# A change to a kernel

A Trainium2 kernel in raw Bass. Each change is traced through the code before it is run; then its result is given, and at the end why.

## The inputs

From the reference program:

~~~python
D_MODEL = 1024
BATCH = 1
SEQ = 256
DEPTH = 2
N_MIXERS = 2
N_CONV_LAYERS = (DEPTH + 1) // 2
N_ATTN_LAYERS = DEPTH // 2
D_FF = 2816
CONV_WIDTH = 3
HEAD_DIM = 64
N_HEADS = D_MODEL // HEAD_DIM
DILATION_GROUPS = ((128, 1), (512, 4), (2048, 16))
N_GROUPS = len(DILATION_GROUPS)
BLOCK = 128
N_BUCKETS = 32
MAX_EXACT = N_BUCKETS // 2
MAX_DISTANCE = 2048
RMS_EPS = 1e-6
NEG_INF = -1e30
DEPTH_2 = 1
RET_HEADS = 4
RET_DK = 128
RET_DV = D_MODEL // RET_HEADS
GDN_HEADS = 4
GDN_DK = 128
GDN_DV = D_MODEL // GDN_HEADS
CHUNK = 64
CONV_K = 4
N_GROUPS_2 = 4
EXPERTS_PER_GROUP = 4
TOP_K = 2
D_FF_EXPERT = 512
ROPE_BASE = 10000.0
NORM_EPS = 1e-6
L2_EPS = 1e-6
N_MOD = 6
RET_QK = RET_HEADS * RET_DK
RET_V = RET_HEADS * RET_DV
GDN_QK = GDN_HEADS * GDN_DK
GDN_V = GDN_HEADS * GDN_DV
IN_WIDTHS = (RET_QK, RET_QK, RET_V, RET_V, GDN_QK, GDN_QK, GDN_V, GDN_V, GDN_HEADS, GDN_HEADS, D_MODEL, D_MODEL)
D_IN = sum(IN_WIDTHS)
F32 = jnp.float32
_drawn_inputs = setup_inputs
def setup_inputs(seed=0):
    out = dict(first_inputs(seed))
    for name, value in second_inputs(seed + 1).items():
        if name != "x":
            out[name + "_2"] = value
    return out
def setup_inputs(seed=0):
    import zlib
    import numpy as np
    out = dict(_drawn_inputs(seed))
    spreads = {}
    factors = {'attn_q_gain': 7.848,
     'attn_k_gain': 7.566,
     'mod_b_2': 4.138,
     'norm_mix_w_2': 8.0,
     'gdn_a_log_2': 4.455,
     'gdn_dt_bias_2': 3.543,
     'gdn_norm_w_2': 8.0,
     'norm_ffn_w_2': 8.0,
     'b_group_2': 8.0,
     'b_router_2': 33.427}
    for name, (base, spread) in spreads.items():
        noise = np.random.default_rng([zlib.crc32(name.encode()), seed]).standard_normal(out[name].shape)
        drawn = base * np.exp(spread * noise) if base else spread * noise
        out[name] = jnp.asarray(drawn.astype(out[name].dtype))
    for name, factor in factors.items():
        out[name] = (out[name] * factor).astype(out[name].dtype)
    return out
~~~

## The kernel

This version passes the check below. Parts that the changes do not touch are left out, as marked.

~~~python
from contextlib import ExitStack
import numpy as np
import concourse.bass as bass
from concourse import mybir
F32 = mybir.dt.float32
F32R = mybir.dt.float32r
ALU = mybir.AluOpType
ACT = mybir.ActivationFunctionType
AX_X = mybir.AxisListType.X
P = 128
T = 256
TT = T // P
D = 1024
KT = D // P
# ... lines 15 to 17 left out
EXPERTS, D_EXP = 16, 512
N_MOE = EXPERTS * D_EXP // STEP_F
GROUPS, EPG = 4, 4
HEADS, DH = 16, 64
ATT_G = 3
DILATION = ((128, 1), (512, 4), (2048, 16))
BUCKETS = 32
RH, DK, DV = 4, 128, 256
# ... lines 26 to 51 left out
N_COLS = _at
RQ, RK, RV, RG, GQKV, GZ, GA, GATE_A, GATE_B = 0, 512, 1024, 2048, 3072, 5120, 6144, 6152, 7176
D_IN = 8200
CHUNKS = (("rq", RQ), ("rk", RK), ("rv0", RV), ("rv1", RV + 512),
# ... lines 56 to 61 stand in the diff
    with ExitStack() as ctx:
        sems = {}
        ORDER = {
            "mix_scalar": (("gd_abs", 1), ("gd_exp", 2), ("gd_beta", 1), ("ret_qkT", 4), ("ret_ss", 8), ("ret_rms", 1), ("gd_tok0", 4),
# ... lines 66 to 82 left out
        def S(name):
            name = COUNTER.get(name, name)
            if name not in sems:
                sems[name] = ctx.enter_context(nc.semaphore(name))
            return sems[name]
        def sb(name, shape, dt=F32, scope=ctx):
            return scope.enter_context(nc.sbuf_tensor(name, shape, dt))
# ... lines 90 to 96 left out
        xn = w16[:, 0:TT * D].rearrange("p (t d) -> p t d", t=TT)
        val = w16[:, TT * D:2 * TT * D].rearrange("p (k t) -> p k t", k=KT)
        cols = sb("cols", [P, N_COLS])
# ... lines 100 to 105 stand in the diff
        modcol = sb("modcol", [P, 4, KT])
        cs = sb("cs", [P, KT])
        amix = sb("amix", [P, 2, KT])
        ps = ctx.enter_context(nc.psum_tensor("ps", [P, 8, 512], F32))
        GU = [(0, 1), (2, 3)]
        ACC = [4, 5, 6, 7]
        bias_vec = nc.dram_tensor("bias_by_distance", (ATT_G * HEADS, P, DIST), F32, kind="Internal")
# ... lines 113 to 119 left out
        with ExitStack() as sc:
            rows_a, rows_b = sb("rows_a", [P, P], F32, sc), sb("rows_b", [P, P], F32, sc)
            FM = ffn_memory(sc, "ffn")
            onehot = sb("onehot", [BUCKETS, DIST], F32, sc)
            relb = sb("relb", [BUCKETS, ATT_G * HEADS], F32, sc)
            bmask = sb("bmask", [ATT_G * HEADS, DIST], F32, sc)
            bvec = sb("bvec", [ATT_G * HEADS, DIST], F32, sc)
# ... lines 127 to 136 left out
        with ExitStack() as sc:
            qT = sb("qT", [P, ATT_G, KT, T], F32, sc)
            kT = sb("kT", [P, ATT_G, KT, T], F32, sc)
            vt = sb("vt", [P, ATT_G, TT, D], F32, sc)
# ... lines 141 to 145 left out
            with ExitStack() as s2:
                bt = [sb(f"bt{i}", [P, ATT_G, T], F32, s2) for i in range(2)]
                prob = [[sb(f"prob{t}{i}", [P, ATT_G * P * (t + 1)], F32, s2) for i in range(2)] for t in range(TT)]
                probT = [sb("probT0", [P, ATT_G * P], F32, s2), sb("probT1", [P, ATT_G * T], F32, s2)]
                amax = sb("amax", [P, 2 * TT], F32, s2)
                namax = sb("namax", [P, 2 * TT], F32, s2)
                asum = sb("asum", [P, TT, HEADS], F32, s2)
                arec = sb("arec", [P, TT, HEADS], F32, s2)
        part = [w16[:, i * 1024:i * 1024 + 1024].rearrange("p (t n) -> p t n", t=TT) for i in range(4)]
        stage, sqr, qnorm = part[0:2], part[2], [part[3], qnorm1]
        att_o = xn
        gate_row = sb("gate_row", [P, 2, D])
        with ExitStack() as sc:
# ... lines 159 to 161 left out
            mod_acc3 = sb("modacc3", [P, 4, 512], F32, sc)
            modb_row = sb("modb_row", [1, 2, D], F32, sc)
# ... lines 164 to 236 left out
            nc.vector.tensor_tensor(lo[u % SPLIT][:, :], raw[u % RAW][:, :], hi[u % SPLIT][:, :].bitcast(F32),
                                    ALU.subtract).then_inc(S("lo_ready"), 1)
        def pe_wait_unit(pe, u, it=None, per=0):
# ... lines 240 to 245 stand in the diff
            return nc.tensor.matmul(dst, w_lo, x_hi, start=False, stop=stop, skip_group_check=True)
        def out_unit(pe, u, o_hi, o_lo, k0, first, last, it=None, per=0):
            pe_wait_unit(pe, u, it, per)
            w_hi = hi[u % SPLIT][:, :].rearrange("p (k n) -> p k n", k=2)
            w_lo = lo[u % SPLIT][:, :].rearrange("p (k n) -> p k n", k=2)
            order = [(k, t) for t in range(TT) for k in range(2)] if last else [(k, t) for k in range(2) for t in range(TT)]
            for k, t in order:
                for n in range(2):
                    ts, ns = slice(t * P, t * P + P), slice(n * 512, n * 512 + 512)
                    last_mm = product(ps[:, ACC[2 * t + n], :], o_hi[:, k0 + k, ts], o_lo[:, k0 + k, ts],
                                      w_hi[:, k, ns], w_lo[:, k, ns], first and k == 0, last and k == 1)
                if last and (k, t) == (1, 0):
                    last_mm.then_inc(S("acc_tile0"), 1)
            last_mm.then_inc(S("pair_used"), 1)
        def tok_unit(pe, u, half, banks, turn=None):
# ... lines 261 to 263 left out
            for k in range(4):
                kk = 4 * half + k
                wait_pair(pe, turn, kk)
                for t in range(TT):
                    ts = slice(t * P, t * P + P)
                    last = product(ps[:, banks[t], :], xT_hi[:, kk, ts], xT_lo[:, kk, ts], w_hi[:, k, :],
                                   w_lo[:, k, :], kk == 0, kk == KT - 1)
            last.then_inc(S("pair_used"), 1)
        def feat_unit(pe, u, bank, turn=None):
# ... lines 273 to 275 left out
            for k in range(KT):
                wait_pair(pe, turn, k)
                for f in range(2):
                    fs = slice(f * P, f * P + P)
                    last = product(ps[:, bank, f * T:f * T + T], w_hi[:, k, fs], w_lo[:, k, fs], xT_hi[:, k, :],
                                   xT_lo[:, k, :], k == 0 and f == 0, k == KT - 1)
            last.then_inc(S("pair_used"), 1)
        def halves_k(u, src, nk):
# ... lines 284 to 295 stand in the diff
        def norm_dve(dve, n):
            for t in range(TT):
                dve.wait_ge(S("norm_rms"), 2 * n + t + 1)
                nc.vector.reciprocal(rstd[:, t:t + 1], rms[:, t:t + 1]).then_inc(S("norm_rstd"), 1)
                dve.wait_ge(S("norm_rstd"), 2 * n + t + 1)
                nc.vector.tensor_scalar(xn[:, t, :], h[:, t, :], rstd[:, t:t + 1], None, ALU.mult).then_inc(S("norm_x"), 1)
        def turn_pe(pe, n, src, ready, counts):
            for t in range(TT):
                pe.wait_ge(S(ready), AT.get(ready, 0) + counts[t])
                for k in range(KT):
                    ins = nc.tensor.transpose(ps[:, k // 2, (k % 2) * T + t * P:(k % 2) * T + t * P + P],
                                              src[:, t, k * P:k * P + P], ident[:, :])
# ... lines 308 to 339 left out
        def ffn_loop(eng, f, step):
            for i in range(f.peel):
                step(i, None)
            with eng.Fori(0, f.loops) as it:
                for b in range(2):
                    step(f.peel + b, it)
        def ffn_sp(sp, f, w_in, w_out, mod_src=None, mod_ring=None, mod_n=0):
            def in_src(i, it, half, part):
                ks = slice(4 * half, 4 * half + 4)
                if f.experts:
                    e = i // 2 if it is None else bass.ds(it + i // 2, 1)
                    src = w_in[part].rearrange("e (k p) f -> p e k f", p=P)
# ... lines 352 to 356 left out
                c = part * D_FF + i * STEP_F
# ... lines 358 to 371 left out
            def step(i, it):
# ... lines 373 to 384 left out
            ffn_loop(sp, f, step)
            load_out(f.n - 1, None)
        def ffn_act(act, f):
            m = f.mem
            def step(i, it):
# ... lines 390 to 406 left out
            ffn_loop(act, f, step)
            hidden(f.n - 1, None)
            round_unit(act, f.out(f.n - 1))
        def ffn_dve(dve, f, mod_ring=None, mod_part=None, mod_acc=None, mod_n=0):
            m = f.mem
            def modulation(i, it):
                b = i - f.peel
                dve.wait_ge(S(f"mod_loaded{b}"), it * 32 + (mod_n * 128 + 32))
                for k in range(4):
# ... lines 416 to 423 left out
                    else:
                        dst = mod_part[:, :] if kk < KT - 1 else mod_acc[:, bass.ds(it, 1), :].rearrange("p a n -> p (a n)")
                        ins = nc.vector.scalar_tensor_tensor(dst, src, cs[:, kk:kk + 1], mod_part[:, :], ALU.mult, ALU.add)
                    ins.then_inc(S("mod_sum" if k < 3 else f"mod_free{b}"), 1)
            def step(i, it):
# ... lines 429 to 435 left out
            def hidden(j, it):
# ... lines 437 to 442 left out
                if f.experts:
# ... lines 444 to 447 left out
                    wv = combB[:, e, :].to_broadcast([P, 2, T])
# ... lines 449 to 456 left out
            ffn_loop(dve, f, step)
            hidden(f.n - 1, None)
            split_unit(dve, f.out(f.n - 1))
        def ffn_pe(pe, f, turn=None):
            m = f.mem
            def step(i, it):
# ... lines 463 to 466 left out
                for half in range(2):
# ... lines 468 to 471 left out
                    for k in range(4):
                        kk = 4 * half + k
                        wait_pair(pe, turn if i == 0 else None, kk)
                        for g in range(2):
                            for ft in range(2):
                                cs_ = slice(g * 256 + ft * P, g * 256 + ft * P + P)
                                last = product(ps[:, GU[b][g], ft * T:ft * T + T], w_hi[:, k, cs_], w_lo[:, k, cs_],
                                               xT_hi[:, kk, :], xT_lo[:, kk, :], kk == 0 and ft == 0, kk == KT - 1)
                    last.then_inc(S("pair_used"), 1)
# ... lines 481 to 486 left out
            ffn_loop(pe, f, step)
# ... lines 488 to 495 left out
        def add_to_h(dve, last_unit, factor):
            for t in range(TT):
                wait_acc(dve, last_unit, t)
                for n in range(2):
                    hs = h[:, t, n * 512:n * 512 + 512]
                    ins = nc.vector.scalar_tensor_tensor(hs, ps[:, ACC[2 * t + n], :], factor, hs, ALU.mult, ALU.add)
# ... lines 502 to 507 left out
        def mod_cols_pe(pe, n):
            pe.wait_ge(S("mod_free1"), 4 * (n + 1))
            for v in range(2):
                for k in range(KT):
                    c = v * 256 + (k % 2) * P
                    last = nc.tensor.matmul(ps[:, 0, v * KT + k:v * KT + k + 1], mod_acc[:, k // 2, c:c + P], ones[:, 0:1],
                                            start=(v == 0 and k == 0), stop=True, skip_group_check=True)
            last.then_inc(S("mod_turned"), 1)
        def mod_cols_dve(dve, n):
            dve.wait_ge(S("mod_turned"), n + 1)
            for v in range(2):
                b = COL["modb"] + MOD_PAIR[n][v] * KT
                nc.vector.tensor_tensor(modcol[:, 2 * n + v, :], ps[:, 0, v * KT:v * KT + KT], cols[:, b:b + KT],
                                        ALU.add).then_inc(S("mod_cols"), 1)
            dve.wait_ge(S("mod_cols"), 2 * n + 2)
            b = COL[("nmix2", "nffn2")[n]]
            nc.vector.scalar_tensor_tensor(amix[:, n, :], modcol[:, 2 * n + 1, :], 1.0, cols[:, b:b + KT], ALU.add,
                                           ALU.mult).then_inc(S("mod_scale"), 1)
        def gates_sp(sp):
            sp.wait_ge(S("h_ready"), 10)
            for v in range(2):
# ... lines 529 to 541 stand in the diff
                nc.scalar.activation(gate_row[:, :, c * 256:c * 256 + 256], ps[:, c, :].rearrange("p (v n) -> p v n", v=2),
                                     ACT.Copy).then_inc(S("gate_row"), 1)
        def add_gated(dve, last_unit, v, tmp, n):
            dve.wait_ge(S("gate_row"), 4)
            for t in range(TT):
# ... lines 547 to 551 left out
                nc.vector.tensor_tensor(h[:, t, :], h[:, t, :], tmp[:, t, :], ALU.add).then_inc(S("h_ready"), 1)
# ... lines 553 to 566 left out
        CB = [(4, 5, 6), (0, 1, 2)]
        def conv_sp(sp):
            src = a["conv_w_in"].rearrange("o (k p) n -> p (o k) n", p=P)
            for i in range(4):
                for part in range(3):
                    u = U0["conv"] + 3 * i + part
                    c = part * D + i * 256
                    load_unit(sp, u, halves_k(u, src[:, :, c:c + 256], KT))
            out_sp(sp, U0["conv_out"], a["conv_w_out"].rearrange("o k n -> (o k) n"))
        def conv_pe(pe, n):
            for i in range(4):
                if i >= 2:
                    pe.wait_ge(S("conv_y"), i - 1)
                for part in range(3):
                    feat_unit(pe, U0["conv"] + 3 * i + part, CB[i % 2][part], n if i == part == 0 else None)
# ... lines 582 to 585 left out
        def conv_act(act):
# ... lines 587 to 592 left out
            for i in range(4):
                for part in range(3):
                    round_unit(act, U0["conv"] + 3 * i + part)
                    if i and part == 1:
# ... lines 597 to 601 left out
        def conv_dve(dve):
            nc.vector.memset(vpad[:, :, 0:2], 0.0).then_inc(S("conv_pad"), 1)
            dve.wait_ge(S("conv_pad"), 1)
            def mix(i):
                wait_used(dve, U0["conv"] + 3 * i + 2)
                dve.wait_ge(S("conv_c"), i + 1)
                bank = ps[:, CB[i % 2][2], :].rearrange("p (f t) -> p f t", f=2)
                nc.vector.tensor_tensor(vpad[:, :, 2:T + 2], c_sb[:, :, :], bank, ALU.mult).then_inc(S("conv_v"), 1)
                dve.wait_ge(S("conv_v"), i + 1)
                for lag in range(CONV_TAPS):
                    if lag:
                        dve.wait_ge(S("conv_lag"), 6 * i + 2 * lag)
                    for f in range(2):
# ... lines 615 to 618 left out
                        else:
                            ins = nc.vector.scalar_tensor_tensor(cacc[:, f, :], v, w, cacc[:, f, :], ALU.mult, ALU.add)
                        ins.then_inc(S("conv_lag"), 1)
                dve.wait_ge(S("conv_lag"), 6 * i + 6)
                bank = ps[:, CB[i % 2][0], :].rearrange("p (f t) -> p f t", f=2)
                nc.vector.tensor_tensor(yval[:, :, :], cacc[:, :, :], bank, ALU.mult).then_inc(S("conv_y"), 1)
# ... lines 625 to 629 left out
            for i in range(4):
                for part in range(3):
                    split_unit(dve, U0["conv"] + 3 * i + part)
                    if i and part == 1:
# ... lines 634 to 639 left out
        NCH = 6 * ATT_G
# ... lines 641 to 644 left out
        def att_sp(sp):
            src = a["attn_w_qkv"].rearrange("o (k p) n -> p (o k) n", p=P)
            for ch in range(NCH):
                for half in range(2):
# ... lines 649 to 660 stand in the diff
        def bias_dve(dve):
            dve.wait_ge(S("bias_mm"), 1)
# ... lines 663 to 669 stand in the diff
                if hd >= 2:
                    pool.wait_ge(S("att_logit"), 2 * (hd - 1))
                src = bass.AP(bias_vec, hd * P * DIST + P - 1, [[DIST - 1, P], [HEADS * P * DIST, ATT_G], [1, T]])
                pool.dma_start(bt[hd % 2][:, :, :], src).then_inc(S(f"bias_tile{hd % 2}"), 16)
        def att_pe(pe, n):
            def turn(ch):
# ... lines 676 to 679 left out
                for pr in range(4):
                    for t in range(TT):
                        last = nc.tensor.transpose(ps[:, 4 + 2 * (q % 2) + pr // 2, (pr % 2) * T + t * P:(pr % 2) * T + t * P + P],
                                                   qnorm[q % 2][:, t, pr * P:pr * P + P], ident[:, :])
                last.then_inc(S("qk_turned"), 1)
            for ch in range(NCH):
                if ch >= 2:
                    pe.wait_ge(S("qkv_copy"), 2 * (ch - 1))
                for half in range(2):
                    tok_unit(pe, U0["att"] + 2 * ch + half, half, (2 * (ch % 2), 2 * (ch % 2) + 1), None if ch else n)
# ... lines 690 to 695 stand in the diff
                hd, t = s // 2, s % 2
                r, pr, w = (hd % 2) * DH, hd // 2, P * (t + 1)
                if s >= 2:
                    pe.wait_ge(S("att_logit"), s - 1)
                for g in range(ATT_G):
                    c = g * w
                    last = nc.tensor.matmul(ps[:, LOG[t] + c // 512, c % 512:c % 512 + w], qT[r:r + DH, g, pr, t * P:t * P + P],
                                            kT[r:r + DH, g, pr, 0:w], start=True, stop=True, skip_group_check=True)
                last.then_inc(S("att_score"), 1)
            def turn_probs(s):
# ... lines 706 to 709 left out
                for c in range(ATT_G * (t + 1)):
                    last = nc.tensor.transpose(ps[:, PT[t] + c // 4, (c % 4) * P:(c % 4) * P + P], prob[t][s // 2 % 2][:, c * P:c * P + P], ident[:, :])
                last.then_inc(S("att_turned"), 1)
            def values(s):
# ... lines 714 to 718 left out
                for g in range(ATT_G):
                    for b in range(nb):
                        c = g * nb + b
                        last = nc.tensor.matmul(ps[:, O[t], (hd % 8) * DH:(hd % 8) * DH + DH], probT[t][:, c * P:c * P + P],
                                                vt[:, g, b, hd * DH:hd * DH + DH], start=(c == 0), stop=(c == ATT_G * nb - 1),
                                                skip_group_check=True)
# ... lines 725 to 730 stand in the diff
                turn_probs(s)
# ... lines 732 to 738 stand in the diff
                u = U0["att"] + 2 * ch
                wait_used(act, u + 1)
                g, c = ch // 6, ch % 6
# ... lines 742 to 747 left out
                if is_qk(ch):
# ... lines 749 to 753 left out
                    nc.scalar.activation(hrms[:, :], hss[:, :], ACT.Sqrt, bias=eps[:, 0:1], scale=1.0 / DH).then_inc(S("qk_rms"), 1)
# ... lines 755 to 767 left out
            for s in range(2 * HEADS):
                hd, t = s // 2, s % 2
                if s + 1 < 2 * HEADS:
                    exp(s + 1)
                if t == 0:
# ... lines 773 to 775 left out
                    nc.scalar.activation(probT[0][:, :], ps[:, 5, 0:ATT_G * P], ACT.Copy).then_inc(S("att_probT0"), 1)
            turn_act(act, n + 1, None, None)
            out_act(act, U0["att_out"])
        def att_dve(dve, n):
            def norm(ch):
# ... lines 781 to 784 left out
                nc.vector.tensor_reduce(hss[:, :], sqr[:, :, :].rearrange("p t (h d) -> p (t h) d", d=DH), AX_X,
                                        ALU.add).then_inc(S("qk_ss"), 1)
# ... lines 787 to 791 left out
                nc.vector.tensor_tensor(qnorm[q % 2][:, :, :].rearrange("p t (h d) -> p (t h) d", d=DH),
                                        stage[q % 2][:, :, :].rearrange("p t (h d) -> p (t h) d", d=DH),
                                        hrstd[:, :].rearrange("p (h o) -> p h o", o=1).to_broadcast([P, TT * 8, DH]),
# ... lines 795 to 812 left out
            def logits(s):
# ... lines 814 to 819 left out
                src = ps[:, 0:2, :].rearrange("p b n -> p (b n)")[:, 0:ATT_G * T] if t else ps[:, 2, 0:ATT_G * P]
                nc.vector.tensor_tensor_reduce(prob[t][hd % 2][:, :].rearrange("p (g w) -> p g w", g=ATT_G),
                                               src.rearrange("p (g w) -> p g w", g=ATT_G), bt[hd % 2][:, :, T - w:T],
                                               1.0, -3.0e38, ALU.add, ALU.max, amax[:, s % 4:s % 4 + 1]).then_inc(S("att_logit"), 1)
                dve.wait_ge(S("att_logit"), s + 1)
                nc.vector.tensor_scalar(namax[:, s % 4:s % 4 + 1], amax[:, s % 4:s % 4 + 1], -1.0, None, ALU.mult).then_inc(S("att_nmax"), 1)
            def half_out(hf):
# ... lines 827 to 830 left out
                for t in range(TT):
                    ins = nc.vector.tensor_tensor(att_o[:, t, hf * 512:hf * 512 + 512].rearrange("p (h d) -> p h d", d=DH),
                                                  ps[:, 6 + t, :].rearrange("p (h d) -> p h d", d=DH),
                                                  arec[:, t, hs].rearrange("p (h o) -> p h o", o=1).to_broadcast([P, 8, DH]), ALU.mult)
# ... lines 835 to 837 left out
            for s in range(2 * HEADS):
                if s + 2 < 2 * HEADS:
                    logits(s + 2)
                if s % 2:
# ... lines 842 to 844 left out
                    nc.vector.tensor_copy(probT[1][:, :], ps[:, 3:5, :].rearrange("p b n -> p (b n)")[:, 0:ATT_G * T]).then_inc(S("att_probT1"), 1)
                if s == HEADS:
# ... lines 847 to 857 left out
        def spread(x, n):
            k = x.shape[-1]
            return x.rearrange("p (k o) -> p k o", o=1).to_broadcast([P, k, n])
        def mix_sp(sp):
# ... lines 862 to 865 left out
            for c, (_, col) in enumerate(CHUNKS):
# ... lines 867 to 871 left out
        def mix_pool(pool):
            pool.wait_ge(S("h_ready"), 12)
            pool.wait_ge(S("gate_sum"), 1)
            loads = ((wab[:, :, :], a["w_in"].rearrange("o (k p) n -> p (o k) n", p=P)[:, :, GA:GA + 8]),
                     (cossin[:, :, :, :], a["cossin"]), (dtab[:, :, :], a["ret_decay"]), (tri[:, :], a["tri"]),
                     (incl[:, :], a["incl"]), (lev1[:, :], a["lev1"]), (levT[:, :, :], a["levT"]),
                     (gnw[:, :], a["gdn_norm_w"].to_broadcast([P, DV])),
                     (row(ALOG, 4), a["gdn_a_log"].to_broadcast([P, 4])),
                     (row(DTB, 4), a["gdn_dt_bias"].to_broadcast([P, 4])))
# ... lines 881 to 884 left out
            for lv in range(1, LEVELS):
                for t in range(TT):
# ... lines 887 to 891 left out
                    nc.gpsimd.tensor_tensor(lvl[lv % 2][:, t, :, :], amatT[:, t, :, :],
                                            levT[:, lv:lv + 1, :].to_broadcast([P, RH, P]), ALU.mult).then_inc(S("gd_lvl"), 1)
# ... lines 894 to 896 left out
        def mix_proj_pe(pe, n):
            pe.wait_ge(S("wab_lo"), 1)
            for t in range(TT):
                for k in range(KT):
                    wait_pair(pe, None if t else n, k)
                    ts = slice(t * P, t * P + P)
                    last = product(ps[:, 4, t * 8:t * 8 + 8], xT_hi[:, k, ts], xT_lo[:, k, ts], wab_hi[:, k, :], wab_lo[:, k, :],
                                   t == 0 and k == 0, k == KT - 1)
            last.then_inc(S("gab_mm"), 1)
# ... lines 906 to 960 left out
        def mix_proj_dve(dve):
# ... lines 962 to 964 left out
            def conv(m):
# ... lines 966 to 968 left out
                for tap in range(GDN_TAPS):
                    if tap:
                        dve.wait_ge(S("gc_tap"), 6 * m + 2 * tap)
                    for f in range(2):
# ... lines 973 to 976 left out
                        else:
                            ins = nc.vector.scalar_tensor_tensor(cacc2[:, f, :], x, w, cacc2[:, f, :], ALU.mult, ALU.add)
# ... lines 979 to 1005 left out
        RO = {0: (0, 1), 1: (2, 3)}
        def ret_pe(pe):
            for x in range(2):
                pe.wait_ge(S("rope_done"), 2 * x + 2)
                src = rot[:, x * 1024:x * 1024 + 1024].rearrange("p (t h d) -> p t h d", t=TT, h=RH)
                for hd in range(RH):
                    for t in range(TT):
                        c = (hd % 2) * T + t * P
                        last = nc.tensor.transpose(ps[:, 2 * x + hd // 2, c:c + P], src[:, t, hd, :], ident[:, :])
                last.then_inc(S("ret_turned"), 1)
            pe.wait_ge(S("ret_qkT"), AT["ret_qkT"] + 4)
            for hd in range(RH):
                q, k = qrT[:, 0, hd, :], qrT[:, 1, hd, :]
                nc.tensor.matmul(ps[:, 4 + hd, 0:T], k[:, 0:P], q, start=True, stop=True, skip_group_check=True)
                nc.tensor.matmul(ps[:, 4 + hd, T:T + P], k[:, P:T], q[:, P:T], start=True, stop=True,
                                 skip_group_check=True).then_inc(S("ret_score"), 1)
            for hd in range(RH):
# ... lines 1023 to 1027 left out
                last = nc.tensor.matmul(ps[:, RO[1][hd // 2], c:c + DV], sT[:, hd, T:T + P], rv[:, 1, v], start=False, stop=True, skip_group_check=True)
            last.then_inc(S("ret_out"), 1)
# ... lines 1030 to 1037 left out
        def sums(act, banks, ss, tag, junk):
# ... lines 1039 to 1046 left out
            nc.scalar.activation(row(ss + 1), row(ss), ACT.Sqrt, bias=eps[:, 0:1], scale=1.0 / DV).then_inc(S(tag + "_rms"), 1)
# ... lines 1048 to 1057 left out
        def ret_dve(dve):
            for x in range(2):
# ... lines 1060 to 1062 left out
                for c in range(2):
# ... lines 1064 to 1071 left out
                    nc.vector.tensor_tensor(dst[:, :, :, c, :].rearrange("p t h d -> p (t h) d"),
                                            rtmp[:, 0, :, :, :].rearrange("p t h d -> p (t h) d"),
                                            rtmp[:, 1, :, :, :].rearrange("p t h d -> p (t h) d"),
                                            ALU.add if c else ALU.subtract).then_inc(S("rope_done"), 1)
# ... lines 1076 to 1081 left out
        def gdn_pe(pe):
            def heads(fn):
                for hd in range(RH):
                    last = fn(hd, slice(hd * P, hd * P + P))
# ... lines 1086 to 1099 left out
            nc.tensor.matmul(ps[:, 7, 16:20], ones[:, :], sm[:, LD, 0:4], start=True, stop=True, skip_group_check=True).then_inc(S("gd_gc"), 1)
            for t in range(TT):
                heads(lambda hd, c: nc.tensor.matmul(ps[:, 5 + t, c], ldB[:, t, hd, :], tri[:, :], start=True, stop=True,
                                                     skip_group_check=True)).then_inc(S("gd_gb"), 1)
# ... lines 1104 to 1111 left out
            for t in range(TT):
                ts = slice(t * P, t * P + P)
                heads(lambda hd, c: nc.tensor.matmul(ps[:, t, c], gT[:, 1, hd, ts], gT[:, 1, hd, ts], start=True, stop=True,
                                                     skip_group_check=True)).then_inc(S("gd_kk"), 1)
            for t in range(TT):
                ts = slice(t * P, t * P + P)
                heads(lambda hd, c: nc.tensor.matmul(ps[:, 2 + t, c], gT[:, 0, hd, ts], gT[:, 1, hd, ts], start=True, stop=True,
                                                     skip_group_check=True)).then_inc(S("gd_qk"), 1)
            pe.wait_ge(S("gd_gc_copy"), AT["gd_gc_copy"] + 2)
            for t in range(TT):
                pe.wait_ge(S("gd_a"), AT["gd_a"] + 4 * t + 4)
                heads(lambda hd, c: nc.tensor.transpose(ps[:, (4, 7)[t], c], amat[:, t, hd, :], ident[:, :])).then_inc(S("gd_at"), 1)
            for t in range(TT):
                pe.wait_ge(S("gd_qkd"), AT["gd_qkd"] + t + 1)
                heads(lambda hd, c: nc.tensor.transpose(ps[:, 5 + t, c], dec[:, t, hd, :], ident[:, :])).then_inc(S("gd_qk_t"), 1)
            pe.wait_ge(S("gd_qg"), AT["gd_qg"] + 1)
            heads(lambda hd, c: nc.tensor.transpose(ps[:, 3, c], gqk[:, 1, 0, hd, :], ident[:, :])).then_inc(S("gd_qg_t"), 1)
# ... lines 1129 to 1132 left out
            for lv in range(1, LEVELS):
                for t in range(TT):
# ... lines 1135 to 1137 left out
                    heads(lambda hd, c: nc.tensor.matmul(ps[:, t, c], lvl[lv % 2][:, t, hd, :], inv[:, t, hd, :], start=True, stop=True,
                                                         skip_group_check=True)).then_inc(S("gd_y"), 1)
                for t in range(TT):
                    pe.wait_ge(S("gd_y_copy"), AT["gd_y_copy"] + 2 * (lv - 1) + t + 1)
                    heads(lambda hd, c: nc.tensor.matmul(ps[:, 2 + t, c], invT[:, t, hd, :], ybuf[:, t, hd, :], start=True, stop=True,
                                                         skip_group_check=True))
                    heads(lambda hd, c: nc.tensor.matmul(ps[:, 4 + t, c], ybuf[:, t, hd, :], invT[:, t, hd, :], start=True, stop=True,
                                                         skip_group_check=True)).then_inc(S("gd_ty"), 1)
# ... lines 1146 to 1154 left out
            heads(lambda hd, c: nc.tensor.matmul(ps[:, 4, c], gqk[:, 1, 1, hd, :], invT[:, 1, hd, :], start=True, stop=True,
                                                 skip_group_check=True)).then_inc(S("gd_w"), 1)
# ... lines 1157 to 1186 left out
        def gdn_act2(act):
# ... lines 1188 to 1202 left out
            nc.scalar.activation(sm[:, QRMS0:QRMS0 + 2, :], sm[:, QSS0:QSS0 + 2, :], ACT.Sqrt, bias=eps[:, 0:1], scale=1.0).then_inc(S("gd_rms"), 1)
# ... lines 1204 to 1237 left out
        def gdn_dve(dve):
            dve.wait_ge(S("gab_mm"), 1)
            for t in range(TT):
                nc.vector.tensor_tensor(th(GX)[:, t, :], ps[:, 4, t * 8:t * 8 + 4], row(DTB, 4), ALU.add).then_inc(S("gd_x"), 1)
# ... lines 1242 to 1259 left out
        def gdn_dve2(dve):
# ... lines 1261 to 1267 left out
            for t in range(TT):
                dve.wait_ge(S("gd_sq"), AT["gd_sq"] + t + 1)
                nc.vector.tensor_reduce(sm[:, QSS0 + t, :], (inv, invT)[t][:, :, :, :].rearrange("p t h n -> p (t h) n"), AX_X,
                                        ALU.add).then_inc(S("gd_ss"), 1)
# ... lines 1272 to 1293 left out
            for t in range(TT):
                dve.wait_ge(S("gd_decay"), AT["gd_decay"] + t + 1)
                nc.vector.tensor_tensor(dec[:, t, :, :], dec[:, t, :, :],
                                        incl[:, :].rearrange("p (o n) -> p o n", o=1).to_broadcast([P, RH, P]), ALU.mult).then_inc(S("gd_mask"), 1)
# ... lines 1298 to 1318 left out
            for t in range(TT):
                nc.vector.tensor_tensor(inv[:, t, :, :], amat[:, t, :, :],
                                        lev1[:, :].rearrange("p (o n) -> p o n", o=1).to_broadcast([P, RH, P]), ALU.mult).then_inc(S("gd_off0"), 1)
# ... lines 1322 to 1326 left out
            for m in (inv, invT):
                for t in range(TT):
                    nc.vector.scalar_tensor_tensor(m[:, t, :, :], m[:, t, :, :], -1.0, eye, ALU.mult, ALU.add).then_inc(S("gd_inv0"), 1)
# ... lines 1330 to 1350 left out
            for t in range(TT):
                nc.vector.tensor_tensor(gr[:, t, :], gr[:, t, :], gg[:, t, :], ALU.add).then_inc(S("merged"), 1)
        RT = {n: i for i, n in enumerate(("gl", "el", "gm", "gx", "ge", "gs", "gtop", "eq", "idx", "imin", "oh", "pr", "sx",
# ... lines 1354 to 1358 left out
        def moe_pool(pool):
            pool.wait_ge(S("h_ready"), 14)
            loads = [(rw[:, :, 0:4], a["w_group"].rearrange("o (k p) n -> p (o k) n", p=P)),
                     (rw[:, :, 4:20], a["w_router"].rearrange("o (k p) n -> p (o k) n", p=P)),
                     (rb[:, 0:4], a["b_group"].to_broadcast([P, 4])),
                     (rb[:, 4:20], a["b_router"].rearrange("o g e -> o (g e)").to_broadcast([P, 16])),
                     (io4[:, :], a["iota4"]), (sel[:, :, :], a["select"]),
                     (now[:, :], a["norm_out_w"].rearrange("(o n) -> o n", o=1).to_broadcast([P, D]))]
# ... lines 1367 to 1379 left out
        def router_pe(pe, n):
            pe.wait_ge(S("rw_lo"), 1)
            for t in range(TT):
                for k in range(KT):
                    wait_pair(pe, None if t else n, k)
                    ts = slice(t * P, t * P + P)
                    last = product(ps[:, 7, t * 20:t * 20 + 20], xT_hi[:, k, ts], xT_lo[:, k, ts], rw_hi[:, k, :], rw_lo[:, k, :],
                                   t == 0 and k == 0, k == KT - 1)
            last.then_inc(S("rt_mm"), 1)
            pe.wait_ge(S("comb_ready"), 2)
            for t in range(TT):
                last = nc.tensor.transpose(ps[0:EXPERTS, 6, t * P:t * P + P], comb[:, t, :], ident[:, :])
            last.then_inc(S("comb_turned"), 1)
            pe.wait_ge(S("combT_ready"), 1)
            for e in range(EXPERTS):
                last = nc.tensor.matmul(ps[:, e // 2, (e % 2) * T:(e % 2) * T + T], sel[:, e, :], combT[:, :], start=True, stop=True,
                                        skip_group_check=True)
            last.then_inc(S("comb_bcast"), 1)
# ... lines 1398 to 1403 left out
        def router_dve2(dve):
# ... lines 1405 to 1409 left out
            def bc(x, n):
                return x.rearrange("p (k o) -> p k o", o=1).to_broadcast([P, x.shape[-1], n])
            def first_of(mask, dst):
                then(nc.vector.scalar_tensor_tensor(R2("idx", 4), R2(mask, 4), -16.0, io2, ALU.mult, ALU.add))
                then(nc.vector.tensor_reduce(R("imin", 1), R2("idx", 4), AX_X, ALU.min))
                then(nc.vector.tensor_tensor(R2(dst, 4), R2("idx", 4), bc(R("imin", 1), 4), ALU.is_equal))
            io2 = io4[:, :].rearrange("p (o n) -> p o n", o=1).to_broadcast([P, TT, 4])
# ... lines 1417 to 1419 left out
            then(nc.vector.tensor_tensor(R2("gl", 4), lg[:, :, 0:4], rb2[:, :, 0:4].to_broadcast([P, TT, 4]), ALU.add))
            then(nc.vector.tensor_tensor(elog2[:, :, :], lg[:, :, 4:20], rb2[:, :, 4:20].to_broadcast([P, TT, 16]), ALU.add))
# ... lines 1422 to 1424 left out
            then(nc.vector.tensor_reduce(R("gs", 1), R2("ge", 4), AX_X, ALU.add))
# ... lines 1426 to 1431 left out
            for t in range(TT):
                then(nc.vector.tensor_reduce(R2("sm", 4)[:, t, :], epick[:, t, :, :].rearrange("p g e -> p e g"), AX_X, ALU.add))
# ... lines 1434 to 1438 left out
            then(nc.vector.scalar_tensor_tensor(R("rest", 4), R("pr", 4), -2.0, R("se", 4), ALU.mult, ALU.add))
# ... lines 1440 to 1443 left out
            then(nc.vector.tensor_tensor(R("w", 4), R("w", 4), R("pr", 4), ALU.add))
            then(nc.vector.tensor_scalar(R("den", 1), R("m3", 1), 1.0, None, ALU.add))
# ... lines 1446 to 1448 left out
            for t in range(TT):
                nc.vector.tensor_tensor(comb[:, t, :].rearrange("p (g e) -> p g e", g=GROUPS), bc(R2("oh", 4)[:, t, :], EPG),
                                        R2("w", 4)[:, t:t + 1, :].to_broadcast([P, GROUPS, EPG]), ALU.mult).then_inc(S("comb_ready"), 1)
# ... lines 1452 to 1458 left out
        def _(sp):
            sp.dma_start(h[:, :, :], a["x"].rearrange("o (t p) d -> p (o t) d", p=P)).then_inc(S("x_loaded"), 16)
            tables = [(ident[:, :], a["identity"])]
# ... lines 1462 to 1467 left out
            for name, dst in (("q_gain", "qgain"), ("k_gain", "kgain")):
                for half in range(2):
                    tables.append((rows_a[COL[dst]:COL[dst] + ATT_G, half * DH:half * DH + DH], a[name].rearrange("o g d -> (o g) d")))
# ... lines 1471 to 1490 left out
        def _(pool):
            nc.gpsimd.memset(eps[:, :], EPS).then_inc(S("eps_set"), 1)
            nc.gpsimd.memset(ones[:, :], 1.0).then_inc(S("ones_set"), 1)
# ... lines 1494 to 1498 left out
        def _(act):
# ... lines 1500 to 1536 left out
        def _(dve):
            norm_dve(dve, 0)
            dve.wait_ge(S("tables_turned"), 2)
            nc.vector.tensor_copy(cols[:, 0:ROWS_A], ps[:, 6, 0:ROWS_A]).then_inc(S("cols_copied"), 1)
            nc.vector.tensor_copy(cols[:, ROWS_A:N_COLS], ps[:, 7, 0:ROWS_B]).then_inc(S("cols_copied"), 1)
            dve.wait_ge(S("cols_copied"), 2)
            g = cols[:, COL["qgain"]:COL["qgain"] + ATT_G]
# ... lines 1544 to 1563 left out
            norm_dve(dve, 4)
            turn_dve(dve, 4)
            att_dve(dve, 4)
# ... lines 1567 to 1572 stand in the diff
            mix_proj_dve(dve)
            gdn_dve(dve)
            ret_dve(dve)
            gdn_dve2(dve)
# ... lines 1577 to 1587 left out
                nc.vector.reciprocal(rstd[:, t:t + 1], rms[:, t:t + 1]).then_inc(S("norm_rstd"), 1)
                dve.wait_ge(S("norm_rstd"), 17 + t)
                nc.vector.scalar_tensor_tensor(moe_g[:, t, :], h[:, t, :], rstd[:, t:t + 1], now[:, :], ALU.mult,
                                               ALU.mult).then_inc(S("out_ready"), 1)
# ... lines 1592 to 1606 stand in the diff
            turn_norm(2, 2)
            ffn_pe(pe, F1, 2)
            mod_cols_pe(pe, 1)
            turn_norm(3, 3)
            ffn_pe(pe, F2, 3)
            turn_norm(4, 4)
            att_pe(pe, 4)
            turn_norm(5, 6)
            ffn_pe(pe, F3, 6)
            gates_pe(pe)
            turn_norm(6, 7)
            mix_proj_pe(pe, 7)
# ... lines 1619 to 1624 stand in the diff
            ffn_pe(pe, FE)
def constants():
    f = np.float32
    dist = 255 - np.arange(DIST)
    onehot = np.zeros((BUCKETS, DIST), f)
    mask = np.full((ATT_G * HEADS, DIST), NEG, f)
    exact = BUCKETS // 2
    for x, d in enumerate(dist):
# ... lines 1633 to 1636 left out
        for g, (window, dil) in enumerate(DILATION):
            if d % dil == 0 and d <= window:
                mask[g * HEADS:(g + 1) * HEADS, x] = 0.0
# ... lines 1640 to 1681 left out
~~~

## The check

Each version is built for the chip and then run in the instruction-level simulator with its race detector on. The run must end, and the outputs must be finite and agree with the reference within bounds. A version can fail by a data race, a semaphore race, a deadlock, NaN or inf, wrong values, a read of memory that it has not written, or a refusal by the build. The simulator fills memory that was never written with NaN and refuses most reads of bytes that still belong to an earlier tile. The race detector takes semaphore waits and drains, with what follows from them, as order. Queue order serves between TensorE's matmuls and transposes, except in the row-tile case below; on another engine it does not order a compute instruction's write after an earlier compute instruction's read, whatever the distance. It also counts as data races, when nothing orders them, two engines on one PSUM bank and 32-partition quadrant, reads included; two matmuls from different row tiles of one tiling mode into one bank and quadrant; and two Pool instructions in which different Q7 cores both read or both write the same 16 partitions, the cores being counted from each operand's start partition. A wait on an engine's compute instruction covers its earlier compute instructions. Most reads of SBUF or PSUM bytes last written under another tensor's name are refused, padding included.

## Change 1, to the kernel above

~~~diff
--- before.py
+++ after.py
@@ -56,6 +56,7 @@
           ("rg0", RG), ("ga0", GATE_A), ("rg1", RG + 512), ("ga1", GATE_A + 512),
           ("gz0", GZ), ("gb0", GATE_B), ("gz1", GZ + 512), ("gb1", GATE_B + 512))
 MOD_PAIR = {0: (0, 1), 1: (3, 4), 3: (2, 5)}
+BRIDGE_NORM, BRIDGE_TURN, BRIDGE_ATT = 16, 10, 12
 LEVELS = 7
 DIST = 384
 def build(nc, a, out):
@@ -100,6 +101,7 @@
         ident = sb("ident", [P, P])
         ones = sb("ones", [P, P])
         eps = sb("eps", [P, 1])
+        root = sb("root", [P, 1])
         ssq = sb("ssq", [P, TT])
         rms = sb("rms", [P, TT])
         rstd = sb("rstd", [P, TT])
@@ -240,6 +242,9 @@
             pe.wait_ge(S("lo_ready"), u + 1 if it is None else it * per + (u + 1))
         def wait_used(eng, u, it=None, per=0):
             eng.wait_ge(S("pair_used"), u + 1 if it is None else it * per + (u + 1))
+        def warm(n, bank):
+            for _ in range(n):
+                nc.tensor.matmul(ps[:, bank, 0:P], ident[:, :], ones[:, :], start=True, stop=True, skip_group_check=True)
         def product(dst, w_hi, w_lo, x_hi, x_lo, start, stop):
             nc.tensor.matmul(dst, w_hi, x_hi, start=start, stop=False, skip_group_check=True)
             nc.tensor.matmul(dst, w_hi, x_lo, start=False, stop=False, skip_group_check=True)
@@ -284,12 +289,14 @@
             dst = raw[u % RAW][:, :].rearrange("p (k n) -> p k n", k=nk)
             return [(dst[:, 0:nk // 2, :], src[:, 0:nk // 2, :]), (dst[:, nk // 2:nk, :], src[:, nk // 2:nk, :])]
         def norm_act(act, n):
+            if n == 0:
+                act.wait_ge(S("eps_set"), 1)
+            nc.scalar.activation(root[:, :], eps[:, :], ACT.Sqrt)
             for t in range(TT):
                 if n:
                     act.wait_ge(S("h_ready"), 2 * n - 1 + t)
                 elif t == 0:
                     act.wait_ge(S("x_loaded"), 16)
-                    act.wait_ge(S("eps_set"), 1)
                 nc.scalar.activation(xn[:, t, :], h[:, t, :], ACT.Square, accum_out=ssq[:, t:t + 1]).then_inc(S("norm_sq"), 1)
                 act.wait_ge(S("norm_sq"), 2 * n + t + 1)
                 nc.scalar.activation(rms[:, t:t + 1], ssq[:, t:t + 1], ACT.Sqrt, bias=eps[:, 0:1], scale=1.0 / D).then_inc(S("norm_rms"), 1)
@@ -529,13 +536,16 @@
                 vec = MOD_PAIR[3][v]
                 sp.dma_start(modb_row[:, v, :], a["mod_b"][:, vec * D:vec * D + D]).then_inc(S("gate_bias"), 16)
         def gates_pe(pe):
-            pe.wait_ge(S("mod_free1"), 12)
-            pe.wait_ge(S("gate_bias"), 32)
+            pe.wait_ge(S("gate_part"), 4)
             for c in range(4):
-                nc.tensor.matmul(ps[:, c, :], ones[:, :], mod_acc3[:, c, :], start=True, stop=False)
-                last = nc.tensor.matmul(ps[:, c, :].rearrange("p (v n) -> p v n", v=2), ones[0:1, :],
-                                        modb_row[0:1, :, c * 256:c * 256 + 256], start=False, stop=True)
+                last = nc.tensor.matmul(ps[:, c, :], ones[:, :], mod_acc3[:, c, :], start=True, stop=True)
             last.then_inc(S("gate_sum"), 1)
+        def gates_dve(dve):
+            dve.wait_ge(S("gate_bias"), 32)
+            dve.wait_ge(S("mod_free1"), 12)
+            for c in range(4):
+                part = mod_acc3[0:1, c, :].rearrange("p (v n) -> p v n", v=2)
+                nc.vector.tensor_tensor(part, part, modb_row[0:1, :, c * 256:c * 256 + 256], ALU.add).then_inc(S("gate_part"), 1)
         def gates_act(act):
             act.wait_ge(S("gate_sum"), 1)
             for c in range(4):
@@ -649,12 +659,17 @@
                     u = U0["att"] + 2 * ch + half
                     load_unit(sp, u, halves_k(u, src[:, 4 * half:4 * half + 4, ch * 512:ch * 512 + 512], 4))
             out_sp(sp, U0["att_out"], a["attn_w_out"].rearrange("o k n -> (o k) n"))
+        BIAS_PARTS = 12
         def bias_pool(pool):
             pool.dma_start(onehot[:, :], a["onehot"]).then_inc(S("bias_in"), 16)
             pool.dma_start(relb[:, :], a["rel_bias"]).then_inc(S("bias_in"), 16)
             pool.dma_start(bmask[:, :], a["dist_mask"]).then_inc(S("bias_in"), 16)
             pool.wait_ge(S("bias_masked"), 1)
-            pool.dma_start(bias_vec.ap(), bvec[:, :].rearrange("p (o x) -> p o x", o=1).to_broadcast([ATT_G * HEADS, P, DIST])).then_inc(S("bias_out"), 16)
+            step = ATT_G * HEADS // BIAS_PARTS
+            for i, r in enumerate(range(0, ATT_G * HEADS, step)):
+                rows = bvec[r:r + step, :].rearrange("p (o x) -> p o x", o=1).to_broadcast([step, P, DIST])
+                wait_used(pool, 2 * i)
+                pool.dma_start(bias_vec.ap()[r:r + step, :, :], rows).then_inc(S("bias_out"), 16)
         def bias_pe(pe):
             pe.wait_ge(S("bias_in"), 48)
             nc.tensor.matmul(ps[0:ATT_G * HEADS, 5, 0:DIST], relb[:, :], onehot[:, :], start=True, stop=True).then_inc(S("bias_mm"), 1)
@@ -663,7 +678,7 @@
             dve.wait_ge(S("bias_in"), 48)
             nc.vector.tensor_tensor(bvec[:, :], ps[0:ATT_G * HEADS, 5, 0:DIST], bmask[:, :], ALU.add).then_inc(S("bias_masked"), 1)
         def att_pool(pool):
-            pool.wait_ge(S("bias_out"), 16)
+            pool.wait_ge(S("bias_out"), 16 * BIAS_PARTS)
             pool.wait_ge(S("qk_turned"), 12)
             pool.wait_ge(S("qk_evac"), 24)
             for hd in range(HEADS):
@@ -690,6 +705,7 @@
                 if ch >= 2 and is_qk(ch - 2):
                     turn(ch - 2)
             pe.wait_ge(S("qkv_copy"), 2 * NCH)
+            warm(BRIDGE_ATT, 7)
             pe.wait_ge(S("qk_evac"), 24)
             LOG, PT, O = {0: 2, 1: 0}, {0: 5, 1: 3}, {0: 6, 1: 7}
             def scores(s):
@@ -725,6 +741,7 @@
                 last.then_inc(S("att_value"), 1)
             scores(0)
             scores(1)
+            warm(BRIDGE_ATT, 7)
             for s in range(2 * HEADS):
                 if s + 2 < 2 * HEADS:
                     scores(s + 2)
@@ -732,7 +749,9 @@
                 if s:
                     values(s - 1)
             values(2 * HEADS - 1)
+            warm(BRIDGE_TURN, 3)
             turn_pe(pe, n + 1, att_o, "att_half", (2, 2))
+            warm(BRIDGE_TURN, 7)
             out_pe(pe, U0["att_out"], xT_hi, xT_lo, n + 1)
         def att_act(act, n):
             def post(ch):
@@ -1567,6 +1586,7 @@
             norm_dve(dve, 5)
             turn_dve(dve, 6)
             ffn_dve(dve, F3, mod_raw3, mod_part3, mod_acc3, 2)
+            gates_dve(dve)
             add_to_h(dve, F3.out(N_FFN - 1), 0.5)
             norm_dve(dve, 6)
             turn_dve(dve, 7)
@@ -1592,15 +1612,18 @@
         @block.tensor
         def _(pe):
             pe.wait_ge(S("tables"), 16 * N_TABLES)
+            pe.wait_ge(S("ones_set"), 1)
             nc.tensor.transpose(ps[:, 6, 0:ROWS_A], rows_a[0:ROWS_A, :], ident[0:ROWS_A, 0:ROWS_A]).then_inc(S("tables_turned"), 1)
             nc.tensor.transpose(ps[:, 7, 0:ROWS_B], rows_b[0:ROWS_B, :], ident[0:ROWS_B, 0:ROWS_B]).then_inc(S("tables_turned"), 1)
-            pe.wait_ge(S("ones_set"), 1)
             def turn_norm(n, k):
+                warm(BRIDGE_NORM, 3)
                 turn_pe(pe, k, xn, "norm_x", (2 * n + 1, 2 * n + 2))
+                warm(BRIDGE_TURN, 7)
             bias_pe(pe)
+            pe.wait_ge(S("cols_copied"), 2)
             turn_norm(0, 0)
             ffn_pe(pe, F0, 0)
-            pe.wait_ge(S("bias_out"), 16)
+            pe.wait_ge(S("bias_out"), 16 * BIAS_PARTS)
             mod_cols_pe(pe, 0)
             turn_norm(1, 1)
             conv_pe(pe, 1)
@@ -1619,6 +1642,7 @@
             ret_pe(pe)
             gdn_pe(pe)
             turn_pe(pe, 8, gr, "merged", (1, 2))
+            warm(BRIDGE_TURN, 7)
             out_pe(pe, U0["mix_out"], xT_hi, xT_lo, 8)
             turn_norm(7, 9)
             router_pe(pe, 9)
~~~

### Trace

1. Hunks in order:
- `BRIDGE_NORM, BRIDGE_TURN, BRIDGE_ATT = 16, 10, 12`: constants.
- `root`: new [P,1] SBUF tensor, 4 bytes per partition.
- `warm(n, bank)`: n TensorE matmuls into `ps[:, bank, 0:128]`, reading `ident` and `ones`, with no wait and no increment.
- `norm_act`: a Sqrt of `eps` into `root` before each norm; the `eps_set` wait moves ahead of it.
- `gates_pe`/`gates_dve`: the bias row is added on VectorE into partition 0 of `mod_acc3`; new semaphore `gate_part`; banks 0 to 3 are still written.
- `bias_pool`: one DMA becomes 12, paced by `pair_used`; `bias_out` waits become 192.
- `att_pe`: `warm` on bank 7 twice, then banks 3 and 7 around `turn_pe`.
- DVE block: `gates_dve` before `add_to_h`.
- PE block: `ones_set` moved earlier, a `cols_copied` wait added, `turn_norm` warms bank 3 before and bank 7 after; one more warm on bank 7 after the `gr` turn.

2. `warm` operands. `ident` is covered by `pe.wait_ge(S("tables"), 16 * N_TABLES)` and `ones` by the moved `ones_set` wait. Both are fp32 [128,128]; the output is 128 fp32 columns, 512 bytes in one bank. It is legal, and results are meant as garbage. What matters is who else touches the bank.

3. `root`. It is written by ScalarE and no printed line reads it. `eps` is read after `act.wait_ge(S("eps_set"), 1)` at n = 0, and ScalarE has that wait behind it for later n. Repeated writes to `root` are separated by waits such as `norm_sq` and `h_ready`. Nothing is wrong here.

4. Gate bias arithmetic. `mod_acc3[0:1, c, :]` seen as [1, 2, 256] gets `modb_row[0:1, :, c*256:...]`, also [1, 2, 256]. The all-ones matmul sums over partitions, so adding the bias on one partition adds it once to every output row, as the former second matmul did. `gate_part` reaches 4 after c = 3 and PE waits for 4. The inputs are waited for by `gate_bias` 32 and `mod_free1` 12. Values agree.

5. Can `gates_dve` block? `gate_bias` comes from SP, which waits `h_ready` 10, the state before F3's norm. `mod_free1` 12 is incremented by VectorE inside the FFN loops, the last of them in `ffn_dve(dve, F3, ...)`, ahead of `gates_dve`. PE reaches `gates_pe` after F3. No cycle appears.

6. Bias DMAs. Step is 48/12 = 4 rows. The waits are `pair_used` ≥ 1 for i = 0, 11 for i = 5 and 23 for i = 11. F0 has 2816/256 = 11 steps, each with two input units and an output unit, so about 33 pairs are used before PE waits for `bias_out`. The total is 12·16 = 192, and both printed waits ask for 192, the full count, so the Trainium skill's warning in "DMA: Bandwidth & Descriptors" about partial counts on a shared semaphore does not apply. Any other `bias_out` wait in the omitted lines is not visible.

7. `turn_norm(0, 0)`. Bank 7 held the transposed table, read by `nc.vector.tensor_copy(cols[:, ROWS_A:N_COLS], ps[:, 7, ...])`. The new `pe.wait_ge(S("cols_copied"), 2)` covers that copy before `warm(10, 7)`. Bank 3 has no earlier user. VectorE's path to the copies is `norm_dve(dve, 0)`, then `tables_turned`, both independent of PE's new wait. Order holds.

8. `turn_norm` 1 and 3, after `mod_cols_pe`. That function writes bank 0, read by `mod_cols_dve`; the warm is in bank 3. Bank 3 was the FFN's `GU[1][1]`, whose hidden read must precede the last output unit that consumes it. The bank 7 warm follows `turn_pe`, whose wait on `norm_x` for t = 1 follows `add_to_h`'s read of bank 7. These look ordered.

9. `turn_norm(6, 7)`. The PE block reads, adjacently, `gates_pe(pe)` then `turn_norm(6, 7)`. `gates_pe` writes `ps[:, c, :]` for c = 0, 1, 2, 3, and ends at `last.then_inc(S("gate_sum"), 1)`. `gates_act` does `act.wait_ge(S("gate_sum"), 1)` and then reads `ps[:, c, :]` for c = 0 to 3, so its fourth activation reads all of bank 3. Does PE wait for that read before writing bank 3 again? The next PE instruction is now the first matmul of `warm(BRIDGE_NORM, 3)`, into `ps[:, 3, 0:128]`, on all 128 partitions.

10. Waits between the two: `gates_pe` has none after its increment, `turn_norm` begins with `warm`, and `warm` has none. The `gate_row` increments are awaited in `add_gated` by VectorE, not here. The first later PE wait is in `turn_pe`, on `norm_x` 13, which comes after the 16 warm matmuls. Before the change that wait stood ahead of any write to banks 0 to 3; now bank 3 is written ahead of it.

11. Consequence. PE starts the warm matmuls as `gate_sum` fires, while ScalarE must first evacuate banks 0, 1 and 2. The write to bank 3 and the ScalarE read are unordered, in the same bank and all quadrants. The Trainium skill's page "PSUM — Partial Sum Buffer" says a TensorE write and a ScalarE read of one bank and quadrant must be semaphore-guarded. The columns 0:128 of gate chunk 3 could also be overwritten by 128.0 or 1.0 sums before they are copied. This is an unordered pair on every schedule.

12. `att_pe`, first warm on bank 7. It stands after `qkv_copy` 36 and before `pe.wait_ge(S("qk_evac"), 24)`. With twelve turns, q = 11 writes banks 4+2·1 = 6 and 7, and its evacuation is what `qk_evac` counts. Whether a copy counted by `qkv_copy` follows that evacuation depends on omitted lines, so this remains a suspicion of the same kind, earlier in time.

13. Later attention warms. The second bank 7 warm follows `qk_evac` 24, and O[1] = 7 is first used by `values(1)` later. Bank 3 before `turn_pe` follows `values(31)`, which consumes `probT[1]` copied from banks 3 and 4. Bank 7 after it follows `att_half` 2, set after the reads of banks 6 and 7. The `gr` case rests on `merged` and on omitted reads of bank 7.

14. Ranking. The certain fault is step 9: the bank 3 warm against `gates_act`'s read of bank 3, with no wait between. Step 12 may be met earlier but has the same class. Wrong gate values would be a consequence, while the race detector should report the unordered accesses. The forecast is a data race on PSUM.

Verdict before the run: it fails with a data race (chance of passing: 3 in 100).

### Result

The version failed with a data race.

~~~text
PsumBankConflict: PSUM bank conflict (core 0): PE WRITE(ps) and the earlier DVE READ(ps) both use PSUM bank 7, partitions 0-31, and nothing orders them: the earlier instruction is DVE instruction #468 and engine PE is only synchronized with DVE instructions through #464.
Prior Instruction I-3506 : DVE TensorScalarPtr out=[dt.float32@kT_set+5632:[[6144, 128], [1, 512]]] in=[dt.float32@ps_set+3584:[[4096, 128], [1, 512]], dt.float32@cols_set+101:[[214, 128], [1, 1]]] op0=AluOpType.mult reverse0=False op1=AluOpType.bypass reverse1=False apply_transpose=False is_tensor_scalar_addr=False is_scalar_tensor_tensor=False is_tensor_tensor_scan=False negate_second_output=False  update:S[qk_evac]++1
Current Instruction I-8626 :  PE Matmult wait:S[qkv_copy]>=36 out=[dt.float32@ps_set+3584:[[4096, 128], [1, 128]]] in=[dt.float32@ones_set:[[128, 128], [1, 128]], dt.float32@ident_set:[[128, 128], [1, 128]]] start_tensor_calc=True stop_tensor_calc=True tile_size=(128, 128) tile_position=(0, 0) 
~~~

## Trying a fix

Step 12 suspected this one: I-8626, the first `warm(BRIDGE_ATT, 7)`, waits only for `qkv_copy` 36, ordering DVE through #464, while #468 still evacuates bank 7 for `qk_evac`. Banks 0 to 3 are free there. Step 9's bank 3 pair also needs `gate_row` 4.

~~~diff
--- before.py
+++ after.py
@@ -706,5 +706,5 @@
                     turn(ch - 2)
             pe.wait_ge(S("qkv_copy"), 2 * NCH)
-            warm(BRIDGE_ATT, 7)
+            warm(BRIDGE_ATT, 3)
             pe.wait_ge(S("qk_evac"), 24)
             LOG, PT, O = {0: 2, 1: 0}, {0: 5, 1: 3}, {0: 6, 1: 7}
@@ -1638,4 +1638,5 @@
             ffn_pe(pe, F3, 6)
             gates_pe(pe)
+            pe.wait_ge(S("gate_row"), 4)
             turn_norm(6, 7)
             mix_proj_pe(pe, 7)
~~~

`qkv_copy` 36 covers the readers of banks 0 to 3, as the same counter guards their reuse per chunk, so bank 3 is free until `turn_probs(1)`, which follows in queue order. `gate_row` 4 puts all four gate copies before the next bank 3 warm; `gates_act` needs only `gate_sum`, so a cycle is unlikely. The remaining risk is the `gr` turn's bank 7 warm or another reader in omitted lines. Chance of passing: 85 in 100.

The patched version passed the check.

The run confirms both edits together; neither was tested alone, and the patched version was not run on a chip. The patch cures both faults. That `qkv_copy` 36 covers the last readers of bank 3, and that `gates_act` can run before the new wait ends, rests partly on left-out lines; the pass bears both out. `gate_row` 4 is the exact count, since the fourth activation reads bank 3. It gives up one overlap: the bank 3 filler before the seventh norm's turn no longer starts while `gates_act` evacuates. All the fillers stay, and no other place shows the slip in printed lines.

## Why change 1 failed

The deciding rule is the checker's: TensorE and VectorE on one PSUM bank and quadrant need an order, reads included. Before the change, the `qk_evac` wait stood ahead of the next PE write and supplied it.

A chip would be exposed too: per the Trainium skill's "PSUM — Partial Sum Buffer", such an overlap raises `PSUM_COLLISION` (status 1004) and readers mostly get wrong data. Whether the two overlap in time was not run.

The trace in hindsight. The forecast was right. The class was reached by another pair, however: step 9's gate race was ranked first, while the reported pair is step 12's, left as a suspicion because the order of `qkv_copy` against the evacuations is in omitted lines. The message settles that doubt: nothing orders them.

Step 11 is false in "128.0 or 1.0 sums": `ident` transposed times `ones` gives 1.0 everywhere.

Steps 9 and 10 hold from the printed lines: no wait lies between `gate_sum` and the bank 3 warm. No run reported that second race, because the check stopped earlier in attention; the patched version puts the `gate_row` wait between them. Step 8's bank 3 ordering rests partly on left-out lines; the patched version keeps those warms and passed.

To carry over. When filler matmuls are inserted between two waits, check for each the PSUM bank and quadrants written, the last reads and writes of them by each other engine, and whether the waits already passed cover those accesses; a wait just below the insertion may be the one that did.
